# A change to a kernel

A Trainium2 kernel in raw Bass. Each change is traced through the code before it is run; then its result is given, and at the end why.

## The inputs

From the reference program:

~~~python
D_MODEL = 1024
BATCH = 1
SEQ = 512
DEPTH = 2
CHUNK = 64
N_EVEN = (DEPTH + 1) // 2
N_ODD = DEPTH // 2
EPS = 1e-6
POOL_WIDTH = D_MODEL // 2
POOL_WINDOWS = (2, 4, 8, 16)
POOL_N_GROUPS = len(POOL_WINDOWS)
POOL_GROUP = POOL_WIDTH // POOL_N_GROUPS
ATT_HEAD_DIM = 64
ATT_HEADS = (D_MODEL // 2) // ATT_HEAD_DIM
ATT_WIDTH = ATT_HEADS * ATT_HEAD_DIM
ATT_PREV_CHUNKS = 8
REL_CLIP = 256
MIX_IN = POOL_WIDTH + 3 * ATT_WIDTH
MIX_OUT = POOL_WIDTH + ATT_WIDTH
SSM_EXPAND = 2
SSM_D_INNER = SSM_EXPAND * D_MODEL
SSM_HEAD_DIM = 64
SSM_HEADS = SSM_D_INNER // SSM_HEAD_DIM
SSM_GROUPS = 8
SSM_HEADS_PER_GROUP = SSM_HEADS // SSM_GROUPS
SSM_D_STATE = 128
SSM_D_CONV = 4
SSM_CONV_DIM = SSM_D_INNER + 2 * SSM_GROUPS * SSM_D_STATE
SSM_IN = SSM_D_INNER + SSM_CONV_DIM + SSM_HEADS
DT_MIN = 0.001
DT_MAX = 0.1
MOE_GROUPS = 4
MOE_EXPERTS_PER_GROUP = 8
MOE_EXPERTS = MOE_GROUPS * MOE_EXPERTS_PER_GROUP
MOE_TOP_K = 2
MOE_D_FF = D_MODEL // 8
N_EVEN_2 = (DEPTH + 1) // 2
def setup_inputs(seed=0):
    out = dict(first_inputs(seed))
    for name, value in second_inputs(seed + 1).items():
        if name != "x":
            out[name + "_2"] = value
    return out
def setup_inputs(seed=0):
    import zlib
    import numpy as np
    out = dict(_drawn_inputs(seed))
    spreads = {}
    factors = {'pool_scale': 3.438,
     'rel_bias': 4.537,
     'ssm_conv_b': 5.634,
     'ssm_norm_w': 2.728,
     'moe_b_group': 6.864,
     'moe_b_expert': 6.677,
     'ev_q_norm_2': 8.0,
     'ev_k_norm_2': 8.0,
     'ev_v_norm_2': 3.865,
     'od_a_re_2': 64.0,
     'od_log_dt_2': 18.171,
     'od_b_re_2': 29.136,
     'od_b_im_2': 28.168,
     'od_c_re_2': 29.672,
     'od_c_im_2': 29.168,
     'ffn_conv_b_2': 3.437,
     'od_a_im_2': 6.325}
    for name, (base, spread) in spreads.items():
        noise = np.random.default_rng([zlib.crc32(name.encode()), seed]).standard_normal(out[name].shape)
        drawn = base * np.exp(spread * noise) if base else spread * noise
        out[name] = __import__('jax').numpy.asarray(drawn.astype(out[name].dtype))
    for name, factor in factors.items():
        out[name] = (out[name] * factor).astype(out[name].dtype)
    return out
~~~

## The kernel

This version passes the check below. Parts that the changes do not touch are left out, as marked.

~~~python
from contextlib import ExitStack
import concourse.bass as bass
from concourse import mybir
F32 = mybir.dt.float32
F32R = mybir.dt.float32r
I32 = mybir.dt.int32
ACT = mybir.ActivationFunctionType
ALU = mybir.AluOpType
AX = mybir.AxisListType
P = 128
SEQ = 512
D = 1024
KD = D // P
NT = SEQ // P
# ... lines 15 to 20 left out
HD = 64
REL_CLIP = 256
SSM_G = 8
SSM_H = 32
SSM_INNER = 2048
EXPERTS = 32
# ... lines 27 to 30 left out
BASE_PAIRS = EXPERTS // 2
EXTRA = 2 * SEQ // PLACES
EXTRA_PAIRS = EXTRA // 2
PAIRS = BASE_PAIRS + EXTRA_PAIRS
PAIR_ORDER = [p for g in range(7) for p in (2 * g, 2 * g + 1, BASE_PAIRS + g)] + [14, BASE_PAIRS + 7, 15]
STEP_OF = {p: s for s, p in enumerate(PAIR_ORDER)}
# ... lines 37 to 53 left out
        self.unit, self.pair, self.bank = 0, 0, 0
# ... lines 55 to 61 left out
    plan = Plan()
# ... lines 63 to 127 left out
    def wait(self, sem, events=1):
        entry = self._entry(sem)
        entry[0] += events
        self.e.wait_ge(sem, entry[1] + entry[0])
# ... lines 132 to 136 left out
    def link(self, ins):
        ins.then_inc(self.chain, 1)
        self.wait(self.chain)
    def loop(self, times, per):
        return Loop(self, times, per)
class Loop:
    def __init__(self, engine, times, per):
        self.engine, self.times, self.per = engine, times, per
    def __enter__(self):
# ... lines 146 to 148 left out
        for sem, n in self.per.items():
            entry = self.engine._entry(sem)
# ... lines 151 to 154 left out
    def __exit__(self, *exc):
        if exc[0] is None:
            for sem, n in self.per.items():
                entry = self.engine._entry(sem)
# ... lines 159 to 170 left out
    for name, _, size in COLUMN_VECTORS:
# ... lines 172 to 177 left out
def build(nc, t, out):
    plan = make_plan()
    ctx = ExitStack()
    def sem(name):
        return ctx.enter_context(nc.semaphore(name))
    def sb(name, shape, dt=F32, where=None):
        return (where or ctx).enter_context(nc.sbuf_tensor(name, shape, dt))
    X = sb("X", [P, KD, SEQ])
# ... lines 186 to 192 left out
    HF = sb("HF", [P, KD, SEQ])
# ... lines 194 to 201 left out
    IDENT = sb("IDENT", [P, P])
    ONES = sb("ONES", [P, P])
# ... lines 204 to 209 left out
    MOD = sb("MOD", [P, 2 * 6 * KD])
    GAIN = sb("GAIN", [P, 4, KD])
    BOTH_GAIN = sb("BOTH_GAIN", [P, KD])
    SQ = sb("SQ", [P, 2, SEQ])
    RSTD = sb("RSTD", [P, SEQ])
    TMP = sb("TMP", [P, 2, SEQ])
# ... lines 216 to 227 left out
    SPARE = sb("SPARE", [P, (4064 - 28 * 4 * S5_TILES) // 4])
# ... lines 229 to 234 left out
    MX = sb("MX", [P, 2, 2, NT])
# ... lines 236 to 276 left out
    HTOK = sb("HTOK", [P, NT, D], F32, r)
    XG = sb("XG", [P, 2, D], F32, r)
    GT = sb("GT", [P, 2, KD, P], F32, r)
# ... lines 280 to 283 left out
    OG = sb("OG", [P, 2, D], F32, r)
# ... lines 285 to 295 left out
    BOTH = sb("BOTH", [P, NT, EXPERTS], F32, r)
    SHARE = sb("SHARE", [P, 2, NT], F32, r)
# ... lines 298 to 315 left out
    CONV = sb("CONV", [P, 2, 4, SEQ], F32, r)
# ... lines 317 to 361 left out
    PL = sb("PL", [P, 2, SEQ], F32R, r)
# ... lines 363 to 400 left out
    PAIR = [ctx.enter_context(nc.psum_tensor(f"PAIR{i}", [P, 2, SEQ], F32)) for i in range(2)]
# ... lines 402 to 416 left out
    consts_ready = sem("consts_ready")
# ... lines 418 to 424 left out
    sq_ready, sq_used, var_ready, root_ready = sem("sq_ready"), sem("sq_used"), sem("var_ready"), sem("root_ready")
# ... lines 426 to 436 left out
    def take_pair(pe, p, turns=0):
        if p // 2 + (0 if isinstance(turns, int) else 1) > 0:
            pe.e.wait_ge(evac[p % 2], turns + p // 2)
        return PAIR[p % 2]
# ... lines 441 to 444 left out
    def pe_hold_clock(pe, o, n):
        for _ in range(n):
            nc.tensor.matmul(o.rearrange("p (t n) -> p t n", n=P), IDENT[:], bcast(ONES[:], 1, NT), start=True, stop=True)
    def unit_channels(pe, u, pair, xh, xl, tiles, first=True, last=True, off=0):
# ... lines 449 to 456 left out
    def first_unit(pe, u, pair, h, off=0):
# ... lines 458 to 475 left out
    def unit_tokens(pe, u, pair, ahead_of_last=None):
        s = u % 2
        pe.e.wait_ge(split_ready, u + 1)
        for tt in range(NT):
# ... lines 480 to 511 left out
    def dve_ada(dve, first, last):
        for n in range(first, last):
            q, j = n // 4, n % 4
            slot, uses, _ = ada_place(n)
# ... lines 516 to 552 left out
    def load_unit(sp, first, second, off=0, u=None):
        if u is None:
            u = sp_unit[0]
            sp_unit[0] += 1
        s = u % 2
        if u >= 2 or not isinstance(off, int):
            sp.wait_ge(split_ready, off + (u - 1))
        for src, dst in (first, second):
            sp.dma_start(dst(RAW[:, s, :]), src).then_inc(landed[s], 16)
    def block_unit(w, c0, rows=KD, row0=0):
        h = rows // 2
        view = w.rearrange("(k p) n -> p k n", p=P)
        part = lambda a, b: (view[:, row0 + a:row0 + b, bass.ds(c0, 256)] if not isinstance(c0, int)
                             else view[:, row0 + a:row0 + b, c0:c0 + 256],
                             lambda raw: raw[:, a * 256:b * 256].rearrange("p (k n) -> p k n", n=256))
        return part(0, h), part(h, rows)
# ... lines 569 to 577 left out
    def sp_load_all(engine):
        sp = engine.e
# ... lines 580 to 582 left out
        def ada(first, last):
            for n in range(first, last):
                slot, uses, before = ada_place(n)
                if before is not None:
                    sp.wait_ge(ada_used, before + 1)
                q, j = n // 4, n % 4
                src = t["ada_w"][q // 6].rearrange("(k p) n -> p k n", p=P)[:, 2 * j:2 * j + 2, (q % 6) * D:(q % 6) * D + D]
                sp.dma_start(ada_piece(slot), src).then_inc(ada_landed[slot], 16)
        def plain(w, n):
            for i in range(n):
                load_unit(sp, *block_unit(w, i * 256))
        def ffn(layer):
            u0 = plan.u[f"ffn{layer}"]
            w = t["ffn_w_up_2"][layer]
            with sp.Fori(0, FB // 2) as i:
                for b in range(2):
                    load_unit(sp, *paired_unit(w, i * 256 + b * P, w, i * 256 + (b * P + FF)), off=i * 2, u=u0 + b)
            w = t["ffn_w_down_2"][layer]
            with sp.Fori(0, 2) as i:
                for c in range(2):
                    for j, (k0, n) in enumerate(((0, 8), (8, 8), (16, 6))):
                        load_unit(sp, *block_unit(w, i * 512 + c * 256, n, k0), off=i * 6, u=u0 + FB + 3 * c + j)
            sp_unit[0] += 34
        def ple(layer):
            wp, wg = t["ple_w_proj_2"][layer], t["ple_w_gate_2"][layer]
            plain(wg, 4)
            for half in range(2):
# ... lines 610 to 615 stand in the diff
        ada(2, 8)
        for i in range(8):
            load_unit(sp, *laid_unit(t["mix_in_units"], i))
# ... lines 619 to 622 left out
        for i in range(4):
            load_unit(sp, *laid_unit(t["mix_out_units"], i))
        sp.wait_ge(bank_ready, plan.b["pool"] + 4)
        ada(24, 48)
        sp_moe(engine, 0)
# ... lines 628 to 633 left out
        with sp.Fori(0, SSM_G // 2) as i:
            for b in range(2):
                u = plan.u["ssm"] + 3 * b
# ... lines 637 to 649 stand in the diff
        ffn(0)
        ple(0)
        w = t["od_w_glu_2"][0]
        sp_s5_tables(engine, 0, 2)
        for i in range(KD):
            if i == 2:
                sp_s5_tables(engine, 2, KD)
            load_unit(sp, *paired_unit(w, i * P, w, D + i * P))
# ... lines 658 to 660 left out
    def pool_constants(engine):
        pool, link = engine.e, engine.link
        pool.memset(IDENT[:], 0.0)
        pool.memset(ONES[:], 1.0)
# ... lines 665 to 673 left out
        pool.affine_select(out=IDENT[:], in_=IDENT[:], compare_op=ALU.not_equal, fill=1.0, base=0,
# ... lines 675 to 677 left out
        pool.affine_select(out=CAUSAL[:], in_=CAUSAL[:], compare_op=ALU.is_ge, fill=NEG, base=SEQ - P,
                           pattern=[[-1, SEQ]], channel_multiplier=1).then_inc(consts_ready, 1)
# ... lines 680 to 702 left out
    def split_units(pool, first, last):
        last = min(last, plan.unit)
        if last - first >= 4:
            with pool.Fori(0, (last - first) // 2) as i:
                for b in range(2):
                    split_unit(pool, first + b, off=i * 2)
        else:
            for u in range(first, last):
                split_unit(pool, u)
# ... lines 712 to 714 left out
    def act_small_loads(act):
        def load(dst, src, s):
            act.e.dma_start(dst, src).then_inc(s, 16)
            n_small[0] += 1
        for layer in range(2):
# ... lines 720 to 736 left out
    def pe_start(pe):
        pe.e.wait_ge(consts_ready, 1)
# ... lines 739 to 754 left out
    FINAL_SQ = SPARE[:, 0:KD]
    FINAL, PLAIN = 4, 8
    def pe_sums(bank, at, weights, tile, first, last):
        for j in range(NT):
            ins = nc.tensor.matmul(bank[32 * j:32 * j + 32, at:at + P], weights, tile[:, j * P:j * P + P], start=first, stop=last)
        return ins
    def pe_norm(pe, n):
# ... lines 762 to 771 stand in the diff
        for j in range(NT):
# ... lines 773 to 810 stand in the diff
        act.e.activation(FINAL_VAR, full_bank(act, b)[:], ACT.Copy).then_inc(bank_free[b % 4], 1)
    def act_high(act, n):
        b = factor_bank(n)
        for k in range(KD):
            if n == FINAL and k == KD - 1:
# ... lines 816 to 819 left out
    def act_square(act, k):
        if k >= 2:
            act.wait(part_used)
        act.e.activation(SQ[:, k % 2, :], X[:, k, :], ACT.Square).then_inc(part_ready, 1)
# ... lines 824 to 832 left out
    def pe_total(pe, n):
        bank = take_bank(pe, plan.b[f"norm{n}"])
        pe.wait(total_ready)
        nc.tensor.matmul(bank[:], ONES[:], RSTD[:], start=True, stop=True).then_inc(bank_ready, 1)
# ... lines 837 to 861 left out
    def dve_norm_final(dve):
        b = plan.b[f"norm{FINAL}"]
        both, one = RSTD[:, 0:P], RSTD[:, P:2 * P]
        dve.link(dve.e.tensor_scalar(both, full_bank(dve, b)[:, 0:P], 1.0 / D, None, ALU.mult))
        c = b + 1
        dve.e.tensor_scalar(one, full_bank(dve, c)[:, 0:P], 1.0 / D, EPS, ALU.mult, ALU.add).then_inc(bank_free[c % 4], 1)
        dve.e.wait_ge(bank_free[c % 4], c // 4 + 1)
        dve.e.scalar_tensor_tensor(both, one, EPS, both, ALU.mult, ALU.add).then_inc(var_ready, 1)
        dve.wait(root_ready)
        dve.e.reciprocal(both, both).then_inc(bank_free[b % 4], 1)
        dve.e.reciprocal(one, one).then_inc(total_ready, 1)
        dve.passed(total_ready, 1)
        b = factor_bank(FINAL)
        factor = full_bank(dve, b)
        for k in range(KD):
            if k >= 4:
                dve.wait(h_ready)
            dve.e.scalar_tensor_tensor(norm_buffer(k), X[:, k, :], BOTH_GAIN[:, k:k + 1], factor[:], ALU.mult, ALU.mult)\
                 .then_inc(norm_pre if k < KD - 1 else bank_free[b % 4], 1)
        dve.passed(h_ready, 4)
    def dve_final_x(dve):
        b = factor_bank(FINAL) + 1
        dve.e.wait_ge(bank_free[b % 4], b // 4 + 1)
        for k in range(KD):
            dve.e.scalar_tensor_tensor(X[:, k, :], X[:, k, :], norm_gain[FINAL](k), FINAL_VAR, ALU.mult, ALU.mult)
    def act_root(act, tile, ready):
        act.wait(ready)
        act.e.activation(tile, tile, ACT.Sqrt).then_inc(root_ready, 1)
    def residual_pairs(n):
        last = plan.p[f"norm{n}"]
        if n in (1, 2, 3, 4):
            return [last - 4 + k // 2 for k in range(KD)]
        return [last - 1] * KD
    def norm_buffer(k):
        return (TMP, SQ)[k // 2 % 2][:, k % 2, :]
# ... lines 897 to 912 stand in the diff
        act_high(act, n)
    def pool_norm(pool):
        for k in range(KD):
# ... lines 916 to 918 left out
        ins = dve.e.tensor_scalar(tile, total, 1.0 / count, EPS, ALU.mult, ALU.add)
# ... lines 920 to 924 left out
        bank, tile = full_bank(dve, b), RSTD[:, 0:columns]
# ... lines 926 to 929 left out
    def dve_norm(dve, n):
# ... lines 931 to 934 left out
        if n == PLAIN:
            for k in range(KD):
                ins = dve.e.scalar_tensor_tensor(HF[:, k, :], X[:, k, :], gain(k), factor[:], ALU.mult, ALU.mult)
# ... lines 938 to 942 left out
        def scale(k):
# ... lines 944 to 958 left out
    def dve_residual(dve, name, n, units_per_pair, gate, first=0):
        for i in range(first, n):
# ... lines 961 to 963 left out
            if gate is None:
                dve.e.tensor_tensor(X[:, c:c + 2, :], pair[:], X[:, c:c + 2, :], ALU.add).then_inc(evac[p % 2], 1)
# ... lines 966 to 1064 left out
    att_sems = [{s: sem(f"att{n}_{s}") for s in ("scaled", "exp", "probs", "turned", "out")} for n in range(2)]
# ... lines 1066 to 1126 left out
    def dve_attention(dve, n, s, bias):
        w = att_sems[n]
        def scale(h):
# ... lines 1130 to 1139 left out
            dve.e.tensor_scalar(MX[:, h % 2, 1, :], MX[:, h % 2, 0, :], -1.0, None, ALU.mult).then_inc(w["scaled"], 1)
# ... lines 1141 to 1174 left out
    def act_attention(act, n, s, pt):
# ... lines 1176 to 1185 left out
        def copy(h):
            p = plan.p[f"att{n}"] + 2 * h
            for i in range(3):
                if i < 2:
                    act.wait(w["turned"])
                    o, done = PAIR[p % 2][:, i, :], evac[p % 2]
# ... lines 1192 to 1205 left out
                high(h // 2 - 1)
        high(HEADS // 2 - 1)
    def pe_after_h(pe, pairs):
# ... lines 1209 to 1215 stand in the diff
    Y_ROWS = [XG[:], OG[:], GT[:].rearrange("p r k n -> p r (k n)"), PAIR_W0[:, 0]]
    up_landed = [sem(f"up_landed{i}") for i in range(3)]
    down_landed = [sem(f"down_landed{i}") for i in range(3)]
# ... lines 1219 to 1221 left out
    steps_of = lambda c: (PAIRS + 1 - c) // 2
# ... lines 1223 to 1225 left out
    def pe_logits(pe, b, wh, wl, n, fresh):
        pe.wait(narrow_ready)
        bank = take_bank(pe, b)
# ... lines 1229 to 1234 left out
        bank = take_bank(pe, b + 1)
        for tt in range(NT):
            ins = nc.tensor.transpose(bank[:, tt * n:tt * n + n], RSTD[0:n, tt * P:tt * P + P], IDENT[0:n, 0:n])
        ins.then_inc(bank_ready, 1)
    def dve_logits(dve, b, n):
        bank = full_bank(dve, b)
# ... lines 1241 to 1249 left out
    def dve_router(dve, layer):
        w = moe_sems
# ... lines 1252 to 1262 left out
        def by_token(tt):
# ... lines 1264 to 1266 left out
            dve.wait(w["summed"])
# ... lines 1268 to 1292 left out
        bank = full_bank(dve, b)
        place, rows = (bank[:, i * NT * EXPERTS:(i + 1) * NT * EXPERTS].rearrange("p (t e) -> p t e", e=EXPERTS) for i in range(2))
# ... lines 1295 to 1329 left out
        dve.e.tensor_scalar(v, full_bank(dve, b)[:, 0:PAIRS], 1.0, None, ALU.subtract).then_inc(bank_free[b % 4], 1)
# ... lines 1331 to 1336 left out
        dve.e.tensor_copy(SLOT_E[:, 0:1], ONES[:, 0:1]).then_inc(w["index"], 1)
# ... lines 1338 to 1347 left out
    def pe_shift(pe, layer):
        b = plan.b[f"shift{layer}"]
        pe.wait(moe_sems["shift"])
        nc.tensor.matmul(take_bank(pe, b)[:, 0:GROUPS + EXPERTS], ONES[:], SHIFT_B, start=True, stop=True).then_inc(bank_ready, 1)
    def act_shift_save(act, layer):
        b = ada_bank(6 * layer + 3)
        act.e.wait_ge(bank_free[b % 4], b // 4 + 1)
        at = (6 * layer + 3) * KD
        to = bass.AP(shift_dram.tensor, layer * D, [[1, P], [P, KD], [1, 1]])
        act.e.dma_start(to, MOD[:, at:at + KD].rearrange("p (k o) -> p k o", o=1), allow_slow_non_contiguous=True).then_inc(shift_saved, 16)
# ... lines 1358 to 1360 left out
    def dve_shift(dve, layer):
# ... lines 1362 to 1364 left out
        shift = MOD[:, q * KD:q * KD + KD]
        dve.link(dve.e.tensor_tensor(SHIFT_W, ROUTER_W[:, layer], bcast(shift, 2, GROUPS + EXPERTS), ALU.mult))
        dve.e.tensor_reduce(SHIFT_B, SHIFT_W.rearrange("p k n -> p n k"), AX.X, ALU.add).then_inc(moe_sems["shift"], 1)
    def dve_shift_end(dve, layer):
        b = plan.b[f"shift{layer}"]
        bias = ROUTER_B[:, layer, :]
        dve.e.tensor_tensor(bias, full_bank(dve, b)[:, 0:GROUPS + EXPERTS], bias, ALU.add).then_inc(bank_free[b % 4], 1)
    def pe_router_logits(pe, layer):
        b, n = plan.b[f"moe{layer}"], GROUPS + EXPERTS
        pe.wait(narrow_ready)
        bank = take_bank(pe, b)
# ... lines 1376 to 1380 left out
        bank = take_bank(pe, b + 1)
        for tt in range(NT):
            ins = nc.tensor.matmul(bank[:, tt:tt + 1], RSTD[:, tt * P:tt * P + P], ONES[:, 0:1], start=True, stop=True)
        ins.then_inc(bank_ready, 1)
        pe.e.wait_ge(bank_free[b % 4], b // 4 + 1)
        bank = take_bank(pe, b + 2)
        for tt in range(NT):
            ins = nc.tensor.transpose(bank[:, tt * n:tt * n + n], LOGIT_ROW[0:n, tt * P:tt * P + P], IDENT[0:n, 0:n])
# ... lines 1389 to 1394 stand in the diff
                act_shift_load(act, n // 2)
            if k < KD - 2:
                act.wait(h_released)
# ... lines 1398 to 1404 stand in the diff
        def by_token(tt):
            pair = take_pair(pe, p0 + tt)
            for k in range(KD):
# ... lines 1408 to 1410 left out
            ins.then_inc(w["summed"], 1)
# ... lines 1412 to 1414 left out
        bank = take_bank(pe, b + 2)
        both = BOTH[:].rearrange("p t e -> p (t e)")
        nc.tensor.matmul(bank[:, 0:NT * EXPERTS], STRICT[:], both, start=True, stop=True)
        nc.tensor.matmul(bank[:, NT * EXPERTS:2 * NT * EXPERTS], ONES[:], both, start=True, stop=True).then_inc(bank_ready, 1)
        by_token(2)
        by_token(3)
        bank = take_bank(pe, b + 3)
        for i in range(2 * NT):
            if i % NT == 0:
                pe.wait(w["mapped"])
            ins = nc.tensor.matmul(bank[:, 0:PAIRS], IN_PLACE[:, i, :], IN_SLOT[:, i, :], start=i == 0, stop=i == 2 * NT - 1)
# ... lines 1426 to 1432 left out
    def act_router(act, layer):
        w, p0 = moe_sems, plan.p[f"moe{layer}"]
        b = plan.b[f"moe{layer}"] + 1
        act.e.wait_ge(bank_free[b % 4], b // 4 + 1)
        act.e.activation(TOKEN_RSTD, TOKEN_RSTD, ACT.Sqrt).then_inc(root_ready, 1)
# ... lines 1438 to 1440 left out
        for tt in range(NT):
            p = p0 + tt
            act.e.wait_ge(evac[p % 2], p // 2 + 1)
            act.e.dma_start(htok_dram[tt * P:tt * P + P, :], HTOK[:, tt, :]).then_inc(w["saved"], 16)
# ... lines 1445 to 1448 left out
    def pe_moe(pe, layer):
        w = moe_sems
# ... lines 1451 to 1454 left out
        def rows(s):
# ... lines 1456 to 1459 left out
            ins.then_inc(w["rows"], 1)
        def up(s):
# ... lines 1462 to 1472 left out
            ins.then_inc(w["up"], 1)
        def turn(s):
# ... lines 1475 to 1477 left out
            nc.tensor.transpose(bank[:, 0:P], HID[:, s % 2, :], IDENT[:]).then_inc(bank_ready, 2)
        def down(s):
# ... lines 1480 to 1491 left out
            ins.then_inc(w["down"], 1)
        if layer:
            pe_s5_vectors(pe)
        pe_hold_clock(pe, take_pair(pe, rows_pair(layer, 0))[:, 0, :], 5)
        rows(0)
        for s in range(PAIRS + 1):
            if s + 1 < PAIRS:
                rows(s + 1)
            if s:
                turn(s - 1)
            if s < PAIRS:
                up(s)
            if s:
                down(s - 1)
        if layer == 0:
            for q in range(9, 12):
                pe_ada(pe, q)
            pe_shift(pe, 1)
# ... lines 1510 to 1516 stand in the diff
                for tt in range(NT):
                    c = (2 * i + m) * P
                    ins = nc.tensor.transpose(pair[:, m, tt * P:tt * P + P], HTOK[:, tt, c:c + P], IDENT[:])
            ins.then_inc(w["y_turned"], 1)
    def act_moe(act, layer):
        w = moe_sems
# ... lines 1523 to 1525 left out
        def hidden(s):
            bank = BANK[slot_bank(layer, s, 0) % 4]
            act.wait(w["up"])
            act.e.activation(HS[:, s % 2, :], bank[:, 0:P], ACT.Silu).then_inc(w["silu"], 1)
        def output(s):
            p = rows_pair(layer, s) + 1
            act.wait(w["down"])
            if s >= 2:
                act.e.wait_ge(scattered[s % 2], 16 * (steps_of(s % 2) * layer + s // 2))
            act.e.activation(OG[:, s % 2, :].rearrange("p (b n) -> p b n", b=2), PAIR[p % 2][:], ACT.Copy).then_inc(evac[p % 2], 1)
        for s in range(PAIRS + 2):
            if s >= 2:
                output(s - 2)
            if 1 <= s <= PAIRS:
                turned(s - 1)
            if s < PAIRS:
                hidden(s)
                if layer:
                    act_s5_slice(act, s)
        for c in range(2):
            act.e.wait_ge(scattered[c], 16 * steps_of(c) * (layer + 1))
        for tt in range(NT):
# ... lines 1548 to 1555 stand in the diff
            dve.e.tensor_scalar(MINUS_HEAD[at:at + HEADS], bcast(IDENT[0:HEADS, 0:HEADS], 2, P), -1.0, None, ALU.mult)
    def dve_moe(dve, layer):
        w = moe_sems
        def rows(s):
            p = rows_pair(layer, s)
            dve.wait(w["rows"])
            dve.e.tensor_copy(GT[:, s % 2].rearrange("p (b k) n -> p b (k n)", b=2), PAIR[p % 2][:]).then_inc(evac[p % 2], 1)
# ... lines 1563 to 1568 left out
        rows(0)
        for s in range(PAIRS):
            if s + 1 < PAIRS:
                rows(s + 1)
# ... lines 1573 to 1580 left out
            dve_minus_head(dve)
            dve_final_gains(dve)
            for par in range(2):
                dve.e.wait_ge(turn_saved[par], 8 * KD)
# ... lines 1585 to 1591 stand in the diff
            p = rows_pair(layer, PAIRS) + i
            dve.wait(w["y_turned"])
            for m in range(2):
                c = 2 * i + m
                ins = dve.e.scalar_tensor_tensor(X[:, c, :], PAIR[p % 2][:, m, :], mod(layer, 5, c), X[:, c, :], ALU.mult, ALU.add)
# ... lines 1597 to 1599 left out
    def pool_moe(pool, layer):
        w = moe_sems
        pool.wait(total_ready)
        pool.e.memset(XG[:], 0.0)
        pool.e.iota(SLOT_AT[:], [[1, PAIRS]], base=0, channel_multiplier=0, allow_small_or_imprecise_dtypes=True)
# ... lines 1605 to 1615 left out
        def gather(s):
            if s >= 2:
                pool.e.wait_ge(w["rows"], PAIRS * layer + s - 1)
# ... lines 1619 to 1621 left out
        def extra_weights(g, matrices):
            if g == 0:
                pool.e.wait_ge(w["experts"], layer + 1)
            else:
                pool.e.wait_ge(w["down"] if 2 in matrices else w["up"], PAIRS * layer + STEP_OF[BASE_PAIRS + g - 1] + 1)
            for m in matrices:
                rows, landed_in = (down_rows, extra_down_landed) if m == 2 else (up_rows[m], extra_up_landed)
# ... lines 1629 to 1651 left out
        for s in range(PAIRS - 3, PAIRS):
            scatter(s)
    def sp_moe(engine, layer):
        w, sp, u0 = moe_sems, engine.e, plan.u[f"moe{layer}"]
        def matrix(i, m):
            src = t[("moe_w1", "moe_w3", "moe_w2")[m]][layer][2 * i:2 * i + 2]
            src = src.rearrange("e (p k) n -> p e (k n)", k=KD) if m < 2 else src.rearrange("e f d -> f e d")
            sp.dma_start(PAIR_BUFFER[i % 3][:, m], src).then_inc((up_landed if m < 2 else down_landed)[i % 3], 16)
        read_pair(engine, plan.p["ssmout"] + 4 if layer else plan.p["mixout"])
# ... lines 1661 to 1671 left out
        for i in range(3, BASE_PAIRS):
            before = PAIRS * layer + STEP_OF[i - 3] + 1
            sp.wait_ge(w["up"], before)
            matrix(i, 0)
# ... lines 1676 to 1683 stand in the diff
    SERIES = [1 / 13, 1 / 11, 1 / 9, 1 / 7, 1 / 5, 1 / 3]
    def at(expr, n, size=1):
        return slice(n, n + size) if isinstance(expr, int) else bass.ds(expr + n, size)
    def settle(act):
        act.e.wait_ge(consts_ready, 1)
# ... lines 1689 to 1702 left out
    def act_softplus(act, y, exp_in, exp_out):
        act.wait(exp_in)
        act.e.activation(y, y, ACT.Exp, scale=-1.0).then_inc(exp_out, 1)
    def pe_dt_rows(pe):
        pe.wait(ssm_sems["log_ready"])
        bank = take_bank(pe, plan.b["dt"] + 2)
        for tt in range(NT):
# ... lines 1710 to 1713 left out
        bank = take_bank(pe, plan.b["dt"] + 3)
        for tt in range(NT):
# ... lines 1716 to 1751 left out
    def dve_dt_columns(dve):
        b = plan.b["dt"] + 3
        dve.link(dve.e.tensor_copy(ACS_COL[:].rearrange("p t h -> p (t h)"), full_bank(dve, b)[:, 0:NT * SSM_H]))
        dve.e.tensor_copy(RSTD[0:1, 0:1], ONES[0:1, 0:1]).then_inc(bank_free[b % 4], 1)
    def pe_ssm_unit(pe, e, c, j):
        pair = take_pair(pe, plan.p["ssm"] + 3 * c + j, turns(e, 3))
# ... lines 1758 to 1763 left out
    def act_ssm_conv(act, e, c, j):
# ... lines 1765 to 1767 left out
        pair = full_pair(act, plan.u["ssm"] + 3 * c + j, p, times(e, 6))
        settle(act)
        for m, ct in enumerate(tiles):
            wc = COLS[:, at(times(e, step), col_at["conv_w"] + 3 * 32 + ct)]
            bc = COLS[:, at(times(e, step), col_at["conv_b"] + ct)]
            act.e.activation(CONV[:, par, first + m, :], pair[:, m, :], ACT.Identity, bias=bc, scale=wc).then_inc(w["conv_in"], 1)
        act.e.wait_ge(evac[p % 2], turns(e, 3) + (p // 2 + 1))
        both = CONV[:, par, first:first + 2, :]
        act.e.activation(both, both, ACT.Silu).then_inc(w["conv_ready"], 1)
    def act_ssm_gate(act, e, c):
        u, p = plan.u["ssm"] + 3 * c + 2, plan.p["ssm"] + 3 * c + 2
        pair = full_pair(act, u, p, times(e, 6))
# ... lines 1780 to 1784 left out
        pair = PAIR[p % 2]
# ... lines 1786 to 1818 left out
        bank = take_bank(pe, ssm_heads_bank(c, m), turns(e, 4))
# ... lines 1820 to 1828 left out
    def pe_ssm_norm(pe, e, c):
        pe.wait(sq_ready)
        bank = take_bank(pe, ssm_norm_bank(c), turns(e, 4))
# ... lines 1832 to 1841 left out
    def act_ssm_square(act, e, c):
# ... lines 1843 to 1845 left out
        act.e.activation(SQ[:], G[:, at(times(e, 4), 2 * c, 2), :], ACT.Square).then_inc(sq_ready, 1)
# ... lines 1847 to 1879 left out
    def dve_ssm_output(dve, e, c):
# ... lines 1881 to 1887 left out
        dve.e.tensor_tensor(G[:, at(times(e, 4), 2 * c, 2), :], TMP[:], ZS[:, par], ALU.mult).then_inc(w["gated"], 1)
    def dve_ssm_variance(dve, e, c):
        bank = full_bank(dve, ssm_norm_bank(c), turns(e, 4))
# ... lines 1891 to 1959 left out
    def dve_ssm(dve):
# ... lines 1961 to 1964 left out
        def group(e, c):
            last = c == SSM_G - 1
# ... lines 1967 to 2010 left out
    def dve_ssm_out(dve):
        dve.e.tensor_copy(RSTD[:, 0:1], ONES[:, 0:1]).then_inc(g_ready, 1)
# ... lines 2013 to 2030 left out
        pair = full_pair(dve, plan.u["ssmout"] + 4 * half + i, p)
# ... lines 2032 to 2036 left out
        u, pair = plan.u["ssmout"] + 4 * half + i, take_pair(pe, plan.p["ssmout"] + 4 * half + i)
# ... lines 2038 to 2086 left out
    def pe_qk_sums(pe, i):
        bank = take_bank(pe, plan.b[("qsums", "ksums")[i]])
        for m in range(4):
            pe.wait(sq_ready)
# ... lines 2091 to 2098 left out
    def act_evin(act):
# ... lines 2100 to 2106 left out
        act.e.wait_ge(unit_done, plan.u["evin"] + 1)
# ... lines 2108 to 2192 left out
    def act_squares(act, i):
        for m in range(4):
            act.e.activation(norm_buffer(m), (Q1, K1)[i][:, m, :], ACT.Square).then_inc(sq_ready, 1)
    def act_qk_root(act, i):
        b = plan.b[("qsums", "ksums")[i]]
        act.e.wait_ge(bank_free[b % 4], b // 4 + 1)
        act.e.activation(QK_RSTD[i][:], QK_RSTD[i][:], ACT.Sqrt).then_inc(root_ready, 1)
# ... lines 2200 to 2220 left out
    def pe_ffn(pe, layer):
# ... lines 2222 to 2229 left out
        with pe.e.Fori(0, 2) as i:
            for c in range(2):
                pair = take_pair(pe, p0 + FB + c, i)
                for j, (k0, n) in enumerate(FFN_PARTS):
                    if c == 0:
                        pe.e.wait_ge(w["hidden_ready"], FB * layer + k0 + n)
                    unit_channels(pe, u0 + FB + 3 * c + j, pair, lambda k: FHH[:, k0 + k, :], lambda k: FHL[:, k0 + k, :], n,
                                  first=j == 0, last=j == 2, off=i * 6)
    def act_ffn(act, layer):
        w, p0 = ffn_sems, plan.p[f"ffn{layer}"]
        def convolve(e, u):
# ... lines 2241 to 2243 left out
            for m in range(2):
                wc = COLS[:, at(times(e, 2), col_at["fconv_w"] + layer * 6 * FB + 4 * FB + m * FB + u)]
                bc = COLS[:, at(times(e, 2), col_at["fconv_b"] + layer * 2 * FB + m * FB + u)]
                act.e.activation((SQ, FUP)[m][:, u % 2, :], PAIR[p % 2][:, m, :], ACT.Identity, bias=bc, scale=wc).then_inc(w["conv_in"], 1)
            act.e.wait_ge(evac[p % 2], turns(e, 1) + (p // 2 + 1))
            act.e.activation(SQ[:, u % 2, :], SQ[:, u % 2, :], ACT.Silu).then_inc(w["gate"], 1)
        def high(e, u):
            act.wait(w["hidden"])
            settle(act)
            act.e.activation(FHH[:, at(times(e, 2), u), :], TMP[:, u % 2:u % 2 + 1, :], ACT.Copy).then_inc(w["hidden_hi"], 1)
# ... lines 2254 to 2257 left out
                convolve(i, u)
        high(None, FB - 2)
        convolve(None, FB - 1)
# ... lines 2261 to 2266 stand in the diff
                act_ple_load(act, layer)
            act_cut(act, 7 + 3 * layer, k)
            act_square(act, k)
    def dve_ffn(dve, layer):
        w, u0, p0 = ffn_sems, plan.u[f"ffn{layer}"], plan.p[f"ffn{layer}"]
        def scale(e, u):
            pair = full_pair(dve, u0 + u, p0 + u, times(e, 2))
            dve.e.tensor_tensor(pair[:], pair[:], bcast(RSTD[:], 1, 2), ALU.mult).then_inc(w["scaled"], 1)
        def convolve(e, u):
            p = p0 + u
            dve.wait(w["conv_in"], 2)
            for sh in (1, 2):
                for m in range(2):
                    wc = COLS[:, at(times(e, 2), col_at["fconv_w"] + layer * 6 * FB + (2 - sh) * 2 * FB + m * FB + u)]
                    acc = (SQ, FUP)[m][:, u % 2, sh:]
                    ins = dve.e.scalar_tensor_tensor(acc, PAIR[p % 2][:, m, :SEQ - sh], wc, acc, ALU.mult, ALU.add)
# ... lines 2283 to 2286 left out
            dve.e.tensor_tensor(TMP[:, u % 2, :], SQ[:, u % 2, :], FUP[:, u % 2, :], ALU.mult).then_inc(w["hidden"], 1)
# ... lines 2288 to 2323 left out
    def pe_ple(pe, layer):
# ... lines 2325 to 2329 left out
        for i in range(1, 4):
            unit_channels(pe, u0 + i, take_pair(pe, p0 + i), hh, hl, KD)
# ... lines 2332 to 2335 left out
        for half in range(2):
            u, p = u0 + 4 + half, p0 + 4 + 2 * half
            pe.e.wait_ge(split_ready, u + 1)
            for q in range(2):
                pair = take_pair(pe, p + q)
# ... lines 2341 to 2348 left out
    def act_ple(act, layer):
        p0 = plan.p[f"ple{layer}"]
        act_ple_rows(act, layer)
        for i in range(4):
            read_pair(act, p0 + i)
            gate = PGATE[:, 2 * i:2 * i + 2, :]
# ... lines 2355 to 2360 stand in the diff
                act.wait(sq_used)
            act.e.activation(SQ[:, k % 2, :], X[:, k, :], ACT.Square).then_inc(sq_ready, 1)
        act.passed(sq_used, 1)
# ... lines 2364 to 2369 left out
    def dve_ple(dve, layer):
# ... lines 2371 to 2377 left out
        for i in range(4):
# ... lines 2379 to 2387 left out
            dve.e.tensor_tensor(X[:, c:c + 2, :], TMP[:], X[:, c:c + 2, :], ALU.add).then_inc(evac[p % 2], 1)
# ... lines 2389 to 2416 left out
    def dve_glu(dve):
        def tile(i):
# ... lines 2419 to 2421 left out
            dve.e.tensor_tensor(X[:, i, :], TMP[:, i % 2, :], X[:, i, :], ALU.add).then_inc(evac[p % 2], 1)
# ... lines 2423 to 2437 left out
    def sp_s5_tables(engine, first, last):
        w, sp = s5_sems, engine.e
        if first == 0:
            engine.wait(w["spilled"], 16)
            for par in range(2):
                engine.wait(turn_saved[par], 8 * KD)
# ... lines 2444 to 2456 left out
        bank = take_bank(pe, b)
# ... lines 2458 to 2467 left out
    def act_s5_vectors(act):
# ... lines 2469 to 2473 left out
        act.e.activation(vec["cos"], vec["q"], ACT.Sin, scale=BELOW_TWO_PI).then_inc(w["vec_out"], 1)
# ... lines 2475 to 2487 left out
        bank = full_bank(dve, b)
# ... lines 2489 to 2496 left out
        tt, ts, stt, nearest = s5_steps(dve)
# ... lines 2498 to 2513 left out
        tt, ts, stt, nearest = s5_steps(dve)
# ... lines 2515 to 2522 left out
        tt, ts, stt, nearest = s5_steps(dve)
# ... lines 2524 to 2537 left out
        tt, ts, stt, nearest = s5_steps(dve)
# ... lines 2539 to 2546 left out
            tt(v["q"], v["q"], v["p"], op)
            tt(S5K[:, o, :], v["q"], v["den"], ALU.mult)
    def pe_evout(pe):
# ... lines 2550 to 2555 stand in the diff
                act.wait(h_released)
            act_cut(act, 6, k)
            act_square(act, k)
        act.passed(h_released, 1)
    def dve_evout(dve):
        dve_residual(dve, "evout", 3, 1, None, 1)
        for k in range(KD):
# ... lines 2563 to 2565 left out
            dve_sum(dve, k, SQ)
    def dve_s5_powers(dve):
        w, v = s5_sems, vec
        tt, ts, stt, nearest = s5_steps(dve)
# ... lines 2570 to 2581 left out
        tt, ts, stt, nearest = s5_steps(dve)
# ... lines 2583 to 2686 left out
    def pe_s5_u_rows(pe, k):
        bank = take_bank(pe, s5_a(k, "u"))
        for i in range(4):
            for j in range(S5_L):
                src = HF[:, k:k + 1, :].rearrange("p k (n l) -> p (k n) l", l=S5_L)[:, :, j]
# ... lines 2692 to 2713 left out
        pair = take_pair(pe, plan.p["s5"] + k)
# ... lines 2715 to 2723 left out
        bank = take_bank(pe, s5_a(k, "kernel"))
# ... lines 2725 to 2735 left out
        bank = take_bank(pe, s5_y(k), t2(e, 3))
# ... lines 2737 to 2742 left out
        bank = take_bank(pe, s5_out(k), t2(e, 3))
# ... lines 2744 to 2777 left out
    def act_s5_w1_blocks(act, k):
# ... lines 2779 to 2782 left out
        for part in range(2):
            for h in range(2):
                rows = slice(h * HD, h * HD + HD)
                ins = act.e.activation(W1X[rows, par, part, :, :, h, :], W1_PR[rows, par, 2 * part], ACT.Copy)
        ins.then_inc(w["w1x"], 1)
    def act_s5_ca_blocks(act, k):
# ... lines 2789 to 2792 left out
        for part in range(2):
            for h in range(2):
                rows = slice(h * HD, h * HD + HD)
# ... lines 2796 to 2818 left out
    def act_s5_gelu(act, e, k):
        w, par, b = s5_sems, k % 2, s5_out(k)
        act.e.activation(SQ[:, par, :], full_bank(act, b)[:], ACT.Gelu_apprx_tanh).then_inc(bank_free[b % 4], 1)
        act.e.wait_ge(bank_free[b % 4], b // 4 + 1)
        settle(act)
        act.e.activation(HH[:, step_at(e, k), :], SQ[:, par:par + 1, :], ACT.Copy).then_inc(hi_ready, 1)
    def act_s5_load_b(act):
        act.e.wait_ge(moe_sems["saved"], 2 * 16 * NT)
# ... lines 2827 to 2832 left out
    def act_s5_tables(act):
        w = s5_sems
        act.wait(w["angles"])
        act.e.activation(TAB[:], TAB[:], ACT.Sin, scale=BELOW_TWO_PI).then_inc(w["tab"], 1)
# ... lines 2837 to 2852 left out
    def act_s5_rows_end(act):
        w, b = s5_sems, plan.b["s5c"]
        for m in range(4):
            bank = full_bank(act, b + m)[:].rearrange("p (t h c) -> p t h c", h=2, c=S5_C)
            for h in range(2):
                rows = slice(h * HD, h * HD + HD)
# ... lines 2859 to 2937 left out
        pair = PAIR[p % 2]
# ... lines 2939 to 2991 left out
    def pe_store(pe):
        b = plan.b["store"]
        for k in range(KD):
            read_pair(pe, plan.p["ple1"] + 4 + k // 2)
            bank = take_bank(pe, b + k)
            for tt in range(NT):
                ins = nc.tensor.transpose(bank[:, tt * P:tt * P + P], X[:, k, tt * P:tt * P + P], IDENT[:])
# ... lines 2999 to 3005 left out
    def act_program(act):
# ... lines 3007 to 3011 left out
        act_shift_save(act, 0)
        act_attention(act, 0, S0, PT0)
        act_router_cut(act, 1)
# ... lines 3015 to 3020 stand in the diff
        act_router(act, 1)
        act_s5_rows(act)
        act_moe(act, 1)
# ... lines 3024 to 3043 left out
        act_ple(act, 1)
    def pe_program(pe):
        pe_start(pe)
# ... lines 3047 to 3053 stand in the diff
        pe_attention(pe, 0, Q0, K0, V0, S0, PT0, False)
        pe.wait(half_ready, 4)
        pe_after_h(pe, plan.p["mixout"])
        pe_matrix(pe, "mixout", 3)
        pe_shift(pe, 0)
        last_unit(pe, plan.u["mixout"] + 3, take_pair(pe, plan.p["mixout"] + 3))
# ... lines 3060 to 3066 stand in the diff
        pe_moe(pe, 1)
        pe_norm_final(pe)
        pe_evin(pe)
        pe_gmlp_end(pe)
# ... lines 3071 to 3076 left out
        pe_norm(pe, PLAIN)
        pe_norm_factor(pe, PLAIN)
# ... lines 3079 to 3082 left out
    def dve_program(dve):
# ... lines 3084 to 3110 left out
        dve_norm(dve, PLAIN)
# ... lines 3112 to 3117 left out
    def pool_program(pool):
# ... lines 3119 to 3121 left out
        pool_norm(pool)
        first_low(pool.e, 1, range(2, 4))
        split_units(pool.e, 2, 4)
        split_units(pool.e, 4, 6)
# ... lines 3126 to 3136 stand in the diff
        split_units(pool.e, plan.u["glu"] + 2, plan.unit)
    def pe_banks_read(pe, b):
        for k in range(b - 4, b):
            pe.e.wait_ge(bank_free[k % 4], k // 4 + 1)
    sp_chain, pe_chain = sem("sp_chain"), sem("pe_chain")
    with ctx:
        block = ctx.enter_context(nc.Block())
        @block.scalar
        def _(eng):
# ... lines 3146 to 3149 left out
        def _(eng):
# ... lines 3151 to 3154 left out
        def _(eng):
            pool_program(Engine(eng, pool_chain))
        @block.tensor
        def _(eng):
# ... lines 3159 to 3162 left out
        def _(eng):
# ... lines 3164 to 3184 left out
    for _, key, _ in COLUMN_VECTORS:
# ... lines 3186 to 3190 left out
~~~

## The check

Each version is built for the chip and then run in the instruction-level simulator with its race detector on. The run must end, and the outputs must be finite and agree with the reference within bounds. A version can fail by a data race, a semaphore race, a deadlock, NaN or inf, wrong values, a read of memory that it has not written, or a refusal by the build. The simulator fills memory that was never written with NaN and refuses most reads of bytes that still belong to an earlier tile.

## Change 1, to the kernel above

~~~diff
--- before.py
+++ after.py
@@ -610,6 +610,9 @@
                 view = wp.rearrange("(k p) n -> p k n", p=P)
                 part = lambda k: (view[:, k, half * 512:half * 512 + 512], lambda raw: raw[:, k * 512:k * 512 + 512])
                 load_unit(sp, part(0), part(1))
+        def y_rows_landed(sp, layer):
+            for tt in range(NT):
+                sp.wait_ge(y_landed[tt], 32 * (layer + 1))
         sp.dma_start(COLS[:, 0:n_cols], t["columns"]).then_inc(cols_landed, 16)
         ada(0, 2)
         sp.dma_start(X[:], t["x_channels"]).then_inc(x_landed, 16)
@@ -637,13 +640,18 @@
                 c = i * 256 + (2 * SSM_INNER + b * P)
                 load_unit(sp, *paired_unit(w, c, w, c + SSM_G * P), off=i * 6, u=u)
                 load_unit(sp, *block_unit(w, i * 512 + (SSM_INNER + b * 256)), off=i * 6, u=u + 1)
+                if b == 0:
+                    y_rows_landed(sp, 0)
                 load_unit(sp, *gate_unit(i * 2 + b), off=i * 6, u=u + 2)
         sp_unit[0] += 24
         for half in range(2):
             for i in range(4):
                 load_unit(sp, *block_unit(t["ssm_w_out"][0], i * 256, KD, half * KD))
         sp_moe(engine, 1)
-        plain(t["ev_w_in_2"][0], 10)
+        for i in range(10):
+            load_unit(sp, *block_unit(t["ev_w_in_2"][0], i * 256))
+            if i == 1:
+                y_rows_landed(sp, 1)
         w = t["ev_w_out_2"][0]
         for i in range(4):
             load_unit(sp, *block_unit(w, i * 256))
@@ -762,10 +770,12 @@
         bank = take_bank(pe, plan.b[f"norm{n}"])
         for k in range(KD):
             pe.wait(sq_ready)
-            ins = pe_sums(bank, 0, ONES[:, 0:32], SQ[:, k % 2, :], k == 0, k == KD - 1)
+            ins = pe_sums(bank, 0, ONES[:, 0:32], square_buffer(n, k), k == 0, k == KD - 1)
             if k < KD - 1:
                 ins.then_inc(sq_used, 1)
         ins.then_inc(bank_ready, 1)
+    def square_buffer(n, k):
+        return SQ[:, k % 2, :] if n == PLAIN else (SQ, TMP)[k // 2 % 2][:, k % 2, :]
     def factor_bank(n):
         return plan.b["factor0"] if n == 0 else plan.b[f"norm{n}"] + (2 if n == FINAL else 1)
     def pe_factor(b, at):
@@ -773,38 +783,47 @@
             ins = nc.tensor.matmul(BANK[b % 4][:, j * P:j * P + P], IDENT[:, 32 * j:32 * j + 1].broadcast_to([P, P]),
                                    RSTD[:, at:at + P], start=True, stop=True)
         ins.then_inc(bank_ready, 1)
-    def pe_norm_factor(pe, n):
+    def pe_turn_identity(o, n):
+        for _ in range(n):
+            nc.tensor.matmul(o[:, 0:P], IDENT[:], ONES[:], start=True, stop=True)
+    def pe_norm_factor(pe, n, idle=None):
+        if idle is not None:
+            pe_turn_identity(take_pair(pe, idle)[:, 0, :], 6)
         b = plan.b[f"norm{n}"]
         pe.e.wait_ge(bank_free[b % 4], b // 4 + 1)
         b = factor_bank(n)
         take_bank(pe, b)
         pe_factor(b, 0)
+        if idle is not None and n != FINAL:
+            pe_turn_identity(PAIR[idle % 2][:, 0, :], 12)
     def pe_norm_final(pe):
         both, one = (take_bank(pe, plan.b[f"norm{FINAL}"] + i) for i in range(2))
         for k in range(KD):
             pe.wait(sq_ready)
-            weighted = pe_sums(both, 0, FINAL_SQ[:, k:k + 1].broadcast_to([P, 32]), SQ[:, k % 2, :], k == 0, k == KD - 1)
-            ins = pe_sums(one, 0, ONES[:, 0:32], SQ[:, k % 2, :], k == 0, k == KD - 1)
+            tile = square_buffer(FINAL, k)
+            weighted = pe_sums(both, 0, FINAL_SQ[:, k:k + 1].broadcast_to([P, 32]), tile, k == 0, k == KD - 1)
+            ins = pe_sums(one, 0, ONES[:, 0:32], tile, k == 0, k == KD - 1)
             if k < KD - 1:
                 ins.then_inc(sq_used, 1)
         weighted.then_inc(bank_ready, 1)
         ins.then_inc(bank_ready, 1)
-        pe_norm_factor(pe, FINAL)
+        pe_norm_factor(pe, FINAL, plan.p["evin"])
         b = factor_bank(FINAL) + 1
         take_bank(pe, b)
         pe.wait(total_ready)
         pe_factor(b, P)
+        pe_turn_identity(PAIR[plan.p["evin"] % 2][:, 0, :], 8)
     def act_norm_final(act):
         pairs = residual_pairs(FINAL)
+        act.e.activation(MX[:, 0, 0, 0:1], ONES[:, 0:1], ACT.Sqrt)
         for k in range(KD):
             if k == 0 or pairs[k] != pairs[k - 1]:
                 for p in (pairs[k] - 1, pairs[k]):
                     act.e.wait_ge(evac[p % 2], p // 2 + 1)
-            if k >= 2:
+            if k >= 4:
                 act.wait(sq_used)
-            act.e.activation(SQ[:, k % 2, :], X[:, k, :], ACT.Square).then_inc(sq_ready, 1)
-        act.e.activation(MX[:, 0, 0, 0:1], ONES[:, 0:1], ACT.Sqrt)
-        act.wait(sq_used)
+            act.e.activation(square_buffer(FINAL, k), X[:, k, :], ACT.Square).then_inc(sq_ready, 1)
+        act.wait(sq_used, 3)
         act_root(act, RSTD[:, 0:2 * P], var_ready)
         act_high(act, FINAL)
         b = factor_bank(FINAL) + 1
@@ -897,16 +916,18 @@
     def act_norm(act, n):
         pairs = residual_pairs(n)
         if n == 0:
+            act.e.wait_ge(consts_ready, 1)
+        act.e.activation(MX[:, 0, 0, 0:1], ONES[:, 0:1], ACT.Sqrt)
+        if n == 0:
             act.e.wait_ge(x_landed, 16)
         for k in range(KD):
             if n and (k == 0 or pairs[k] != pairs[k - 1]):
                 for p in (pairs[k] - 1, pairs[k]):
                     act.e.wait_ge(evac[p % 2], p // 2 + 1)
-            if k >= 2:
+            if k >= 4:
                 act.wait(sq_used)
-            act.e.activation(SQ[:, k % 2, :], X[:, k, :], ACT.Square).then_inc(sq_ready, 1)
-        act.e.activation(MX[:, 0, 0, 0:1], ONES[:, 0:1], ACT.Sqrt)
-        act.wait(sq_used)
+            act.e.activation(square_buffer(n, k), X[:, k, :], ACT.Square).then_inc(sq_ready, 1)
+        act.wait(sq_used, 3)
         act_root(act, RSTD[:, 0:P], var_ready)
         if n == 0:
             act_first_high(act)
@@ -1209,7 +1230,7 @@
         for s in range(2):
             pe.e.wait_ge(evac[s], pairs // 2)
     moe_sems = {s: sem(f"moe_{s}") for s in ("exp_in", "exp_out", "consts", "mask", "experts", "mapped", "index", "saved", "silu",
-                                             "summed", "rows", "up", "down", "combined", "shift", "y_turned")}
+                                             "summed", "first_part", "rows", "up", "down", "combined", "shift", "y_turned")}
     gathered = [sem("gathered0"), sem("gathered1")]
     scattered = [sem("scattered0"), sem("scattered1")]
     y_landed = [sem(f"y_landed{tt}") for tt in range(NT)]
@@ -1389,6 +1410,7 @@
         ins.then_inc(bank_ready, 1)
     def act_router_cut(act, n):
         p0 = plan.p[f"norm{n}"] - 4
+        act.e.activation(MX[:, 0, 0, 0:1], ONES[:, 0:1], ACT.Sqrt)
         for k in range(KD):
             read_pair(act, p0 + k // 2)
             if k == 0:
@@ -1398,7 +1420,6 @@
             act_cut(act, n, k)
             act_square(act, k)
         act.passed(h_released, 1)
-        act.e.activation(MX[:, 0, 0, 0:1], ONES[:, 0:1], ACT.Sqrt)
     def pe_router(pe, layer):
         w, b, p0 = moe_sems, plan.b[f"moe{layer}"] + 1, plan.p[f"moe{layer}"]
         pe_router_logits(pe, layer)
@@ -1510,7 +1531,7 @@
         pair = take_pair(pe, rows_pair(layer, PAIRS))
         for tt in range(NT):
             pe.wait(w["combined"])
-            pe_hold_clock(pe, pair[:, 0, :], (3, 3, 2, 0)[tt])
+            pe_hold_clock(pe, pair[:, 0, :], (1, 1, 1, 0)[tt])
         for i in range(4):
             pair = take_pair(pe, rows_pair(layer, PAIRS) + i)
             for m in range(2):
@@ -1548,8 +1569,11 @@
             for r in range(2):
                 row = r * SEQ + tt * P
                 act.e.dma_start(Y_ROWS[tt][:, r, :], y_dram[row:row + P, :]).then_inc(y_landed[tt], 16)
-        if layer == 0:
-            act_shift_save(act, 1)
+        act.e.activation(MX[:, 0, 0, 1:2], ONES[:, 0:1], ACT.Sqrt)
+        for tt in range(NT):
+            act.wait(y_landed[tt], 32)
+            act.e.activation(HTOK[:, tt, :], Y_ROWS[tt][:, 0, :], ACT.Identity, scale=SHARE[:, 0, tt:tt + 1])\
+               .then_inc(w["first_part"], 1)
     def dve_minus_head(dve):
         dve.link(dve.e.tensor_scalar(MINUS_HEAD[:], bcast(ONES[:, 0:HEADS], 2, P), 0.0, None, ALU.mult))
         for at in (0, 32, 64, 96):
@@ -1585,7 +1609,7 @@
         for tt in range(NT):
             src = Y_ROWS[tt]
             dve.wait(y_landed[tt], 32)
-            dve.link(dve.e.tensor_scalar(HTOK[:, tt, :], src[:, 0, :], SHARE[:, 0, tt:tt + 1], None, ALU.mult))
+            dve.wait(w["first_part"])
             dve.e.scalar_tensor_tensor(HTOK[:, tt, :], src[:, 1, :], SHARE[:, 1, tt:tt + 1], HTOK[:, tt, :], ALU.mult, ALU.add)\
                  .then_inc(w["combined"], 1)
         for i in range(4):
@@ -1676,8 +1700,8 @@
             matrix(i, 1)
             sp.wait_ge(w["down"], before)
             matrix(i, 2)
-        for tt in range(NT):
-            engine.wait(y_landed[tt], 32)
+        last = max(i for i in range(BASE_PAIRS) if i % 3 == 1)
+        sp.wait_ge(w["up"], PAIRS * layer + STEP_OF[last] + 1)
     ssm_sems = {s: sem(f"ssm_{s}") for s in ("exp_in", "exp_out", "log_ready", "cum_ready", "cum_saved", "conv_in", "conv_ready",
                                              "decay_in", "decay_out", "masked", "first_head", "gated")}
     row_landed = [sem("decay_row_landed0"), sem("decay_row_landed1")]
@@ -2261,6 +2285,7 @@
         high(None, FB - 1)
     def act_down(act, layer):
         p0 = plan.p[f"ffn{layer}"] + FB
+        act.e.activation(MX[:, 0, 0, 0:1], ONES[:, 0:1], ACT.Sqrt)
         for k in range(KD):
             read_pair(act, p0 + k // 2)
             if k == KD - 2:
@@ -2355,6 +2380,7 @@
             act.e.activation(gate, gate, ACT.Sigmoid).then_inc(ple_gate, 1)
     def act_ple_squares(act):
         p0 = plan.p["ple0"] + 4
+        act.e.activation(MX[:, 0, 0, 0:1], ONES[:, 0:1], ACT.Sqrt)
         for k in range(KD):
             read_pair(act, p0 + k // 2)
             if k >= 2:
@@ -2550,6 +2576,7 @@
         pe_matrix(pe, "evout", 3)
         last_unit(pe, plan.u["evout"] + 3, take_pair(pe, plan.p["evout"] + 3))
     def act_evout(act):
+        act.e.activation(MX[:, 0, 0, 0:1], ONES[:, 0:1], ACT.Sqrt)
         for k in range(KD):
             read_pair(act, plan.p["evout"] + k // 2)
             if k < KD - 2:
@@ -3015,6 +3042,7 @@
         act_router(act, 0)
         act_moe(act, 0)
         act_norm(act, 2)
+        act_shift_save(act, 1)
         act_ssm(act)
         act_ssm_out(act, 1)
         act_router_cut(act, 3)
@@ -3047,7 +3075,7 @@
         pe_norm(pe, 0)
         pe_ada(pe, 0)
         pe_ada(pe, 1)
-        pe_norm_factor(pe, 0)
+        pe_norm_factor(pe, 0, plan.p["mixin"])
         pe_mixin(pe)
         pe_pool(pe)
         pe_ada(pe, 5)
@@ -3060,7 +3088,7 @@
         pe_router(pe, 0)
         pe_moe(pe, 0)
         pe_norm(pe, 2)
-        pe_norm_factor(pe, 2)
+        pe_norm_factor(pe, 2, plan.p["ssm"])
         pe_ssm(pe)
         pe_ssm_out(pe)
         pe_router(pe, 1)
@@ -3126,11 +3154,15 @@
         pool_strip(pool.e)
         split_units(pool.e, 6, plan.u["moe0"])
         pool_moe(pool, 0)
-        split_units(pool.e, plan.u["norm2"], plan.u["norm2"] + 2)
+        split_units(pool.e, plan.u["norm2"], plan.u["norm2"] + 1)
+        pool.e.wait_ge(moe_sems["combined"], NT)
+        split_units(pool.e, plan.u["norm2"] + 1, plan.u["norm2"] + 2)
         pool_norm(pool)
         split_units(pool.e, plan.u["norm2"] + 2, plan.u["moe1"])
         pool_moe(pool, 1)
-        split_units(pool.e, plan.u["norm5"], plan.u["norm5"] + 2)
+        split_units(pool.e, plan.u["norm5"], plan.u["norm5"] + 1)
+        pool.e.wait_ge(moe_sems["combined"], 2 * NT)
+        split_units(pool.e, plan.u["norm5"] + 1, plan.u["norm5"] + 2)
         pool_norm(pool)
         split_units(pool.e, plan.u["norm5"] + 2, plan.u["glu"])
         pool_s5(pool)
~~~

### Trace

1. Inventory, in the diff's order.
- `y_rows_landed` is added: SP waits on `y_landed[tt]` at 32 per layer. It is called before each gate unit at `b == 0`, and after unit 1 of `evin`.
- `square_buffer` gives SQ and TMP alternately. `pe_norm`, `pe_norm_final`, `act_norm` and `act_norm_final` use it, and the `sq_used` waits are redistributed.
- `pe_turn_identity` writes into `PAIR[idle % 2]` around the norm factors of norms 0, 2 and FINAL.
- The Sqrt warm-ups writing `MX[:, 0, 0, 0:1]` move or are new. A new one in `act_moe` writes column 1.
- Semaphore `first_part` is added, and ACT now makes the first product into HTOK.
- Hold-clock counts shrink.
- `sp_moe` ends on `w["up"]` instead of `y_landed`.
- `act_shift_save(act, 1)` moves after `act_norm(act, 2)`.
- Pool splits the first two units separately, with a `combined` wait between them.

2. Square ring. ACT writes `square_buffer(n, k)`: k=0,1 go to SQ[0,1], k=2,3 to TMP[0,1], k=4 to SQ[0] again, k=7 to TMP[1]. PE increments `sq_used` for k=0..6, seven in all. ACT waits once each at k=4,5,6,7, then `act.wait(sq_used, 3)`: 4+3=7. At k=4 it needs one increment, which is PE's read of k=0, the previous holder of SQ[0]. At k=7 it needs four, covering k=3 in TMP[1]. The ring closes, and the counter is level for the next norm.

3. Do reader and writer agree on the buffer for PLAIN? `act_ple_squares` still writes `SQ[:, k % 2, :]` with a wait from k=2, and `square_buffer` returns SQ for `n == PLAIN`. They agree. Norms 1 and 3 go through `act_cut` and `act_square`, with `part_ready`, and do not use `pe_norm`.

4. Can TMP still be in use when ACT squares into it? `act_norm(2)` and `act_norm_final` wait on `evac` of the residual pairs before k=0 and k=2. DVE posts those after its earlier work, so DVE's own use of TMP precedes. For norm 0 only X must have landed; any TMP use by startup code is in omitted lines. DVE overwrites TMP as `norm_buffer(0)` only after the factor bank, which follows PE's sums over all eight squares. No printed access conflicts.

5. Warm-ups. At norm 0 `ONES` is read after `wait_ge(consts_ready, 1)`, which Pool posts after the memset. In `act_router_cut(1)` the write of MX column 0 now comes straight after attention. Could DVE still read `MX[:, 0, 0, :]`? Its reader is the `-1.0` multiply that posts `scaled`, part of the chain ACT's exponentials and probabilities follow through to the `turned` copies, so the last head's read is done. `act_evout` stands after attention 1 likewise. The `act_moe` write uses column 1, apart from norm 2's column 0. The values are never used.

6. HTOK's first product. ACT waits `y_landed[tt]` by 32, then writes `HTOK[:, tt, :]` with `scale=SHARE[:, 0, tt:tt + 1]`, a legal [P,1] float32 pointer on ScalarE. DVE waits `first_part` once per tt, then reads HTOK. Layer 0 totals 4, layer 1 totals 8, with one producer in order. This wait replaces the old `link`, so the read after write is covered.

7. Who wrote SHARE before ACT reads it? DVE in the router, whose lines are partly omitted. DVE then runs `rows`, whose `evac` PE needs before `up`, and ACT has waited `w["up"]` and `w["down"]` for every pair. Is the HTOK store still reading? `saved` precedes Pool's gathers, and those precede the scatters that ACT waited for. Both orders hold.

8. `y_landed` counts. Each tt gets two DMAs of 16, so 32 per layer; SP uses absolute 32 and 64, ACT and DVE relative 32 each. The repeated SP wait inside `Fori` is on an absolute level already met after the first trip, so it needs no loop bookkeeping. An intermediate value is never used, which matches the Trainium skill's DMA page: only the full increment means the data landed.

9. Early loads into RAW. The old wait held SP until all expert pairs and the row loads were over; now `last = 13`. PAIR_ORDER places pairs 12, 13, 22 at steps 18, 19, 20, so the wait is `up >= 24*layer + 20`, if PAIRS is 24 as PAIR_ORDER implies. Pairs 14 and 15 use buffers 2 and 0. Does RAW share bytes with a buffer still in use? The declarations of PAIR_BUFFER are left out; the chosen wait fits a RAW shared with buffer 1's up matrices (two of 8 KiB, equal to RAW's two slots as `load_unit` uses them). Could RAW share bytes with Y_ROWS? In the earlier version SP loaded after `y_landed` with nothing ordering it behind DVE's reads of those rows, and that version raced nowhere, so no such sharing exists.

10. Splits. Pool splits unit 0 after `pool_moe`, whose last scatter follows the last output and so the last `down`; the weights are consumed by then. Unit 1 now waits `combined >= NT` (layer 1: 2*NT), posted by DVE at four per layer. The absolute numbers 4 and 8 match. With one unit, `last - first` is 1, taking the plain loop, so `split_ready` still rises one per unit.

11. Is there a cycle? SP loads units 0 and 1, then waits for y rows; ACT issues those after the scatters, which need no later unit. Pool waits for `combined`, which needs no later unit. The third unit's load waits for unit 0's split. PE needs those units only after the norm. No cycle appears.

12. Idle matmuls. `take_pair(pe, plan.p["ssm"])` waits `evac[p % 2] >= p // 2`, all earlier pairs of that parity drained; the following phase takes the same p again with start set. BANK[0..3] are separate from the pairs, so the factor is untouched. At FINAL the pair is `evin`'s and `pe_evin` follows directly. Nobody reads the junk.

13. `act_shift_save(act, 1)` now follows norm 2 and precedes `act_router_cut(act, 3)`, which loads it. Its `bank_free` threshold is still a minimum, MOD's shift columns stay unchanged, and `shift_saved` receives its increments in the same order.

14. Weighing. The riskiest new access is SP's early write of RAW during the last MoE pairs. The closing line is `sp.wait_ge(w["up"], PAIRS * layer + STEP_OF[last] + 1)`, supported by the sharing argument of step 9 though the declaration is omitted. If that failed it would be a data race. TMP at norm 0 is second. No printed line shows a fault, so a pass is forecast.

Verdict before the run: it passes the check (chance of passing: 75 in 100).

### Result

The version passed the check. It also gave the right result on a Trainium2 chip.

## Why change 1 passed

A near version failed with a data race:

~~~text
RaceCondition: Single-core race (core 0)
READ(ONES) without proper synchronization with prior op WRITE(ONES) which is Pool instruction #6, but this READ is only synchronized with Pool instructions through #4.
Prior Instruction I-2934 :  PL Memset out=[dt.float32@ONES_set:[[128, 128], [1, 128]]] mode=Const constant=1065353216 
Current Instruction I-54 : ACT Activation out=[dt.float32@MX_set:[[16, 128], [1, 1]]] in=[dt.float32@ONES_set:[[128, 128], [1, 1]], 0, 1, 0] func=ActivationFunctionType.Sqrt 
~~~

From that version to this one:

~~~diff
--- before.py
+++ after.py
@@ -916,4 +916,6 @@
     def act_norm(act, n):
         pairs = residual_pairs(n)
+        if n == 0:
+            act.e.wait_ge(consts_ready, 1)
         act.e.activation(MX[:, 0, 0, 0:1], ONES[:, 0:1], ACT.Sqrt)
         if n == 0:
@@ -1568,5 +1570,5 @@
                 row = r * SEQ + tt * P
                 act.e.dma_start(Y_ROWS[tt][:, r, :], y_dram[row:row + P, :]).then_inc(y_landed[tt], 16)
-        act.e.activation(MX[:, 0, 0, 0:1], ONES[:, 0:1], ACT.Sqrt)
+        act.e.activation(MX[:, 0, 0, 1:2], ONES[:, 0:1], ACT.Sqrt)
         for tt in range(NT):
             act.wait(y_landed[tt], 32)
~~~

The easiest place to break was the warm-up that `act_norm` now runs ahead of the squares. For norm 0 its old position followed the squares and their `act.wait(sq_used)`, which PE posts after matmuls that read `ONES` behind its own `pe.e.wait_ge(consts_ready, 1)`. Moved to the front, `act.e.activation(MX[:, 0, 0, 0:1], ONES[:, 0:1], ACT.Sqrt)` reads `ONES`, which Pool fills with `pool.memset(ONES[:], 1.0)`. The passing version keeps it right with `if n == 0:` and `act.e.wait_ge(consts_ready, 1)`. Pool raises `consts_ready` on the later `affine_select` of `CAUSAL`, after the memset in its program.

The near version lacks that wait. Its message names exactly this pair: the Pool Memset I-2934 of `ONES` (Pool instruction #6) and the ACT Sqrt I-54, ordered only behind Pool instructions through #4. The rule comes from the message and the code: a read on one engine needs a wait that covers the other engine's write, and an early position on ACT's queue supplies none.

The `act_moe` warm-up's move to `MX[:, 0, 0, 1:2]` separates it from the column 0 writes of the next norm. The message does not concern it, and no run shows that edit alone.

The other new accesses are ordered by waits, either new or already in front of them, among them `dve.wait(w["first_part"])` for HTOK and the `act.wait(sq_used)` under `if k >= 4` for the squares.

The trace in hindsight. The forecast was right. Step 5 decided the tied risk: it placed the read of `ONES` "after `wait_ge(consts_ready, 1)`, which Pool posts after the memset", which is the wait the near version lacks. Step 14 ranked the RAW load as riskiest instead.

The recounts agree: seven `sq_used` increments against 4 + 3 waits, 24 pairs, pair 13 at step 19, hence `up` at 20 per layer, and `y_landed` at 32 and 64.

Step 9 rested on the left-out declarations of RAW and PAIR_BUFFER, step 4 partly on omitted startup code, step 7 on omitted router lines, and step 10 on Pool's omitted scatter lines. The pass settles these doubts for the checker, and the chip run gave the right result.

To carry over. When a warm-up or dummy instruction is moved to the front of an engine's work, check that its input, even a constant, is still covered by a wait, direct or through another engine, that follows its write, since the waits it used to follow no longer precede it.
